# A change to a kernel

A Trainium2 kernel in raw Bass. Each change is traced through the code before it is run; then its result is given, and at the end why.

## The inputs

From the reference program:

~~~python
D_MODEL = 1024
BATCH = 1
SEQ = 256
DEPTH = 1
CHUNK = 64
D_CONV = 3 * D_MODEL // 4
CONV_WIDTH = 31
D_SSM = D_MODEL // 4
SSM_GROUP = 16
N_SSM_GROUPS = D_SSM // SSM_GROUP
SSM_STATE = 64
D_IN = 2 * D_CONV + D_SSM + 2 * D_MODEL
N_EXPERTS = 32
TOP_K = 4
D_FF_EXPERT = D_MODEL
SWIGLU_LIMIT = 7.0
SWIGLU_ALPHA = 1.702
MOE_BLOCK = 256
NORM_EPS = 1e-6
kernel_name = "hybrid_conformer_s5_moe_block"
_drawn_inputs = setup_inputs
def setup_inputs(seed: int = 0) -> dict:
    key = jax.random.key(seed)
    ks = jax.random.split(key, 32)
    f32 = jnp.float32
    L, D, G, P, H = DEPTH, D_MODEL, N_SSM_GROUPS, SSM_STATE, SSM_GROUP
    E, F = N_EXPERTS, D_FF_EXPERT
    def nrm(k, shape, scale):
        return jax.random.normal(k, shape, f32) * scale
    log_step = jax.random.uniform(ks[9], (L, G), f32, math.log(1e-3), math.log(1e-1))
    a_re = -0.5 + nrm(ks[7], (L, G, P), 0.01)
    a_im = math.pi * jnp.arange(P, dtype=f32)[None, None, :] + nrm(ks[8], (L, G, P), 0.01)
    return {
        "x": nrm(ks[0], (BATCH, SEQ, D), 1.0),
        "norm_mix_g": 1.0 + nrm(ks[1], (L, D), 0.05),
        "w_in": nrm(ks[2], (L, D, D_IN), D ** -0.5),
        "conv_w": nrm(ks[3], (L, CONV_WIDTH, D_CONV), CONV_WIDTH ** -0.5),
        "conv_b": nrm(ks[4], (L, D_CONV), 0.02),
        "conv_ln_g": 1.0 + nrm(ks[5], (L, D_CONV), 0.05),
        "conv_ln_b": nrm(ks[6], (L, D_CONV), 0.02),
        "w_conv_out": nrm(ks[10], (L, D_CONV, D), D_CONV ** -0.5),
        "ssm_a_re": a_re,
        "ssm_a_im": a_im,
        "ssm_log_step": log_step,
        "ssm_b_re": nrm(ks[11], (L, G, P, H), (2 * H) ** -0.5),
        "ssm_b_im": nrm(ks[12], (L, G, P, H), (2 * H) ** -0.5),
        "ssm_c_re": nrm(ks[13], (L, G, H, P), (2 * P) ** -0.5),
        "ssm_c_im": nrm(ks[14], (L, G, H, P), (2 * P) ** -0.5),
        "ssm_d": nrm(ks[15], (L, D_SSM), 1.0),
        "w_ssm_glu": nrm(ks[16], (L, D_SSM, D_SSM), D_SSM ** -0.5),
        "b_ssm_glu": nrm(ks[17], (L, D_SSM), 0.02),
        "w_ssm_out": nrm(ks[18], (L, D_SSM, D), D_SSM ** -0.5),
        "w_out": nrm(ks[19], (L, D, D), D ** -0.5),
        "norm_ffn_g": 1.0 + nrm(ks[20], (L, D), 0.05),
        "w_router": nrm(ks[21], (L, D, E), D ** -0.5),
        "b_router": nrm(ks[22], (L, E), 0.01),
        "w_gate_up": nrm(ks[23], (L, E, D, 2 * F), D ** -0.5),
        "b_gate_up": nrm(ks[24], (L, E, 2 * F), 0.02),
        "w_down": nrm(ks[25], (L, E, F, D), F ** -0.5),
        "b_down": nrm(ks[26], (L, E, D), 0.02),
        "norm_final_g": 1.0 + nrm(ks[27], (D,), 0.05),
    }
def setup_inputs(seed=0):
    import zlib
    import numpy as np
    out = dict(_drawn_inputs(seed))
    spreads = {}
    factors = {'conv_ln_b': 2.916,
     'ssm_a_re': 64.0,
     'b_ssm_glu': 7.726,
     'b_gate_up': 5.38,
     'b_down': 6.171,
     'ssm_a_im': 2.75,
     'ssm_b_re': 4.07,
     'ssm_b_im': 5.884,
     'ssm_c_re': 3.614,
     'ssm_c_im': 3.244}
    for name, (base, spread) in spreads.items():
        noise = np.random.default_rng([zlib.crc32(name.encode()), seed]).standard_normal(out[name].shape)
        drawn = base * np.exp(spread * noise) if base else spread * noise
        out[name] = __import__('jax').numpy.asarray(drawn.astype(out[name].dtype))
    for name, factor in factors.items():
        out[name] = (out[name] * factor).astype(out[name].dtype)
    return out
~~~

## The kernel

This version passes the check below. Parts that the changes do not touch are left out, as marked.

~~~python
import numpy as np
import concourse.bass as bass
from concourse import mybir
from contextlib import ExitStack
F32 = mybir.dt.float32
BF16 = mybir.dt.bfloat16
I32 = mybir.dt.int32
U32 = mybir.dt.uint32
ALU = mybir.AluOpType
ACT = mybir.ActivationFunctionType
AX = mybir.AxisListType
D = 1024
T = 256
TT = T // 128
KD = D // 128
DC = 768
KC = DC // 128
W = 31
DS = 256
G, P, H = 16, 64, 16
ST = G * P // 128
E = 32
TOPK = 4
FF = 1024
CAP = 64
MORE = T // CAP - 1
EPS = 1e-6
CH = 2048
SLOTS = 24
PER = 12
NCH = 15
WRING = 6
ORDER = [3, 0, 4, 1, 6, 5, 2] + list(range(7, 15))
TWO_PI = 6.283185307179586
C1 = 6.28125
C2 = float(np.float32(np.round((TWO_PI - C1) * 2 ** 20) / 2 ** 20))
C3 = float(TWO_PI - C1 - C2)
ROUND = 12582912.0
SCAN_TAPS = 4
WARM = 4, 8
LEVELS = 8
BLOCK_STEPS = 15
AGAIN_STEPS = 6
MORE_STEPS = MORE * BLOCK_STEPS + AGAIN_STEPS
def build(nc, x, norm_mix_g, w_in, conv_w, conv_b, conv_ln_g, conv_ln_b, w_conv_out,
          ssm_a_re, ssm_a_im, ssm_log_step, ssm_b_re, ssm_b_im, ssm_c_re, ssm_c_im, ssm_d,
          w_ssm_glu, b_ssm_glu, w_ssm_out, w_out, norm_ffn_g, w_router, b_router,
          w_gate_up, b_gate_up, w_down, b_down, norm_final_g, out):
    with ExitStack() as ctx:
        def sb(name, shape, dt=F32):
            return ctx.enter_context(nc.sbuf_tensor(name, shape, dt))
        def sem(name):
            return ctx.enter_context(nc.semaphore(name))
        ring = sb("ring", [128, SLOTS * CH])
        def at(slot, n, off=0):
            return ring[:, slot * CH + off:slot * CH + off + n]
        def grid(ap, *dims):
            names = "abcd"[:len(dims)]
            sizes = {c: d for c, d in zip(names[1:], dims[1:])}
            return ap.rearrange(f"p ({' '.join(names)}) -> p {' '.join(names)}", **sizes)
        wconv = grid(at(6, 3 * CH), KC, D)
        wssm = grid(at(12, CH), 2, D)
        wout = grid(at(13, 4 * CH), KD, D)
        wglu = grid(at(22, 512, 1536), 2, DS)
        cosT, sinT = grid(at(9, CH), ST, T), grid(at(10, CH), ST, T)
        braw = grid(at(11, 512), 2, 2, 128)
        bu = [grid(at(11, 512, 512 * i), 2, T) for i in range(2)]
        wz = [grid(at(11, 512, 1024 + 512 * i), 2, T) for i in range(2)]
        ygelu, yglu = grid(at(11, 512), 2, T), grid(at(11, 512, 512), 2, T)
        squares = grid(at(17, CH), TT, D)
        gateC = grid(at(17, CH), KD, T)
        gateS = grid(at(18, CH), KD, T)
        tab_tmp = at(18, 1024), at(18, 1024, 1024)
        bias32 = ring[0:96, 16 * CH:17 * CH]
        bT = grid(at(20, 512, 512), 2, 2, 128)
        cT = grid(at(20, 512), 2, 2, 128)
        PADT = T + W - 1
# ... lines 78 to 85 left out
        NX = len(xs)
        h2T = grid(at(18, CH), TT, KD, 128)
        gffn = at(19, D)
        lg = grid(at(20, 64, 1280), TT, E)
# ... lines 90 to 93 left out
        idxf = grid(at(20, 16, 1696), TT, 8)
        pe4 = grid(at(20, 8, 1712), TT, TOPK)
        gmT = ring[0:E, 20 * CH + 1728:20 * CH + 1728 + T]
        wrt = grid(at(19, KD * E, D), KD, E)
        bdown = ring[0:E, 20 * CH:20 * CH + D]
        tri, ones = at(20, 128, 1024), at(20, 128, 1152)
        rows = sb("rows", [128, TT, D])
        x_sb = rows
        area = sb("area", [128, 3584])
        hT = grid(area[:, 0:2048], KD, T)
        uT = grid(area[:, 2048:2560], 2, T)
        q_pool = grid(area[:, 2560:3072], 2, T)
        ones_1, diag = area[:, 2560:2688], grid(area[:, 2688:2944], TT, 128)
        rstd_all = area[:, 3072:3328]
        sig_a = grid(area[:, 3072:3584], 2, T)
        mean, rstdc = area[:, 3072:3328], area[:, 3328:3584]
        gc, sg, lc = area[:, 0:512], area[:, 512:1024], area[:, 1024:1536]
        actT = grid(area[:, 1536:2048], 4, 128)
        hrow, yrow = area[:, 2048:2560], area[:, 2560:3072]
        heT = grid(area[:, 3072:3584], 4, 128)
        ident = sb("ident", [128, 128])
        iota = sb("iota", [128, T], BF16)
        rank = sb("rank", [128, TT, E + 1])
        gate = sb("gate", [128, TT, E + 1])
        pick = sb("pick", [128, TT, CAP])
        spread = sb("spread", [128, TT, 2, CAP])
        spT = sb("spT", [128, 2, TT, 128])
# ... lines 121 to 123 left out
        nums = sb("nums", [1, 2 * E + 1], I32)
        numf = spread[0:1, :, :, :].rearrange("p t d s -> p (t d s)")[:, 0:3 * E + 1]
        late = spread[:, :, :, :].rearrange("p t d s -> p (t d s)")
        par = late[:, 0:54]
        taps = grid(late[:, 54:54 + KC * W], KC, W)
        mag = late[:, 240:248]
        par_rows = ring[0:54, 12 * CH:12 * CH + 128]
        tap_rows = at(22, DC)[0:W, :]
        ssb = grid(at(12, 256, 128), 2, ST, H)
        bbar = grid(at(12, 256, 384), 2, ST, H)
        btmp = grid(at(12, 128, 640), ST, H)
        pw = grid(at(12, LEVELS * 2 * ST, 768), LEVELS, 2, ST)
        brow = ring[0:1, 19 * CH + 1984:19 * CH + 1984 + E]
        sm = sb("sm", [128, 12])
        cld = grid(at(22, 256, 1024), 2, 2, P)
        gmask = at(12, 8, 1000)
        gpairs = at(12, 4, 1008)
        pmask = grid(at(12, 4, 996), 2, 2)
        hmask = at(12, 2, 1016)
        bank = [ctx.enter_context(nc.psum_tensor(f"bank{i}", [128, 512], F32)) for i in range(8)]
        p_ls, p_g, p_cb, p_lg, p_lb = par[:, 0:8], par[:, 8:16], par[:, 16:22], par[:, 22:28], par[:, 28:34]
        p_d, p_bg, p_re, p_im = par[:, 34:36], par[:, 36:38], par[:, 38:46], par[:, 46:54]
        log_steps = ring[0:ST, 12 * CH + 1018:12 * CH + 1020]
        ss, rstd, ss4 = sm[:, 0:2], sm[:, 2:4], sm[:, 4:8]
        top_sum, neg_top = sm[:, 8:10], sm[:, 10:12]
        dt8, th, lrdt, kk, rr, ra, den, t1, t2, fr, fi, pool_tmp = (at(12, ST, 900 + ST * n) for n in range(12))
        x_in = [sem(f"x_in{t}") for t in range(TT)]
# ... lines 151 to 160 left out
        wout_in = sem("wout_in")
        ffn_in = sem("ffn_in")
        down_in = sem("down_in")
        fin_in = sem("fin_in")
        slot_in = [sem(f"slot_in{i}") for i in range(SLOTS)]
        stored = sem("stored")
        dve_own = sem("dve_own")
# ... lines 168 to 216 left out
        x1_pe = sem("x1_pe")
        wout_used = sem("wout_used")
        x1_sq = sem("x1_sq")
        var_h = sem("var_h")
        std_h = sem("std_h")
        h_ready = sem("h_ready")
        h2T_pe = sem("h2T_pe")
        h2T_act = sem("h2T_act")
        h2T_dve = sem("h2T_dve")
        logits_pe = sem("logits_pe")
        top8 = sem("top8")
        probs = sem("probs")
        mask_ready = sem("mask_ready")
        cum_pe = sem("cum_pe")
        gates_ready = sem("gates_ready")
        gmT_pe = sem("gmT_pe")
        gmT_sb = sem("gmT_sb")
        bdown_pe = sem("bdown_pe")
        nums_ready = sem("nums_ready")
        biasb_ready = sem("biasb_ready")
        pick_ready = sem("pick_ready")
        h_pe = sem("h_pe")
# ... lines 239 to 265 left out
        def _(sp):
# ... lines 267 to 276 left out
            def load_win(c):
                if c >= WRING:
                    sp.wait_ge(win_pe, c - WRING + 1)
                sp.dma_start(grid(at(c % WRING, CH), KD, 256),
                             win_v[:, :, ORDER[c] * 256:ORDER[c] * 256 + 256]).then_inc(win_in[c % WRING], 16)
            load_win(0)
# ... lines 283 to 296 left out
            sp.wait_ge(tables, 1)
            sp.wait_ge(dve_f, 1)
            sp.dma_start(wssm, w_ssm_out[0].rearrange("(k p) n -> p k n", p=128)).then_inc(wssm_in, 16)
            def load(e, j, half):
                if j < KD:
                    src, dst = gu_v[e, j], at(half * PER + j, CH)
                else:
                    src, dst = dn_v[e, j - KD], grid(at(half * PER + j, CH), 2, D)
                sp.dma_start(dst, src).then_inc(slot_in[half * PER + j], 16)
            sp.wait_ge(y_pe, ST)
            sp.dma_start(gffn, norm_ffn_g.to_broadcast([128, D])).then_inc(ffn_in, 16)
            sp.dma_start(wrt, w_router[0].rearrange("(k p) n -> p k n", p=128)).then_inc(ffn_in, 16)
            sp.dma_start(brow, b_router).then_inc(ffn_in, 16)
            sp.dma_start(bdown, b_down[0]).then_inc(down_in, 16)
            sp.wait_ge(states, ST)
            load(1, 11, 1)
            load(0, 9, 0)
            load(0, 10, 0)
            def load_over_win(js):
                for j in js:
                    sp.wait_ge(win_pe, NCH - WRING + (j - (NCH - WRING)) % WRING + 1)
                    load(0, j, 0)
            load_over_win((3, 4, 5, 0))
            sp.wait_ge(biasb_ready, 1)
            sp.dma_start(wout, w_out[0].rearrange("(k p) n -> p k n", p=128)).then_inc(wout_in, 16)
# ... lines 322 to 325 left out
            load(0, 11, 0)
            load(1, 0, 1)
            sp.wait_ge(conv_pe, 4)
            for j in (6, 7, 8):
                load(0, j, 0)
            load(1, 9, 1)
            for j in (1, 2, 3, 4):
                sp.wait_ge(wout_used, j)
                load(1, j, 1)
            load(1, 5, 1)
            sp.wait_ge(logits_pe, TT)
            load(1, 6, 1)
            load(1, 7, 1)
            sp.wait_ge(bdown_pe, 1)
            sp.wait_ge(pick_ready, 1)
            load(1, 8, 1)
            sp.wait_ge(nums_ready, 1)
            any_more = sp.value_load(nums[0:1, 2 * E:2 * E + 1], min_val=0, max_val=E)
            with sp.Fori(0, E // 2 - 1) as i:
                for half in range(2):
                    e = i * 2 + half
                    with sp.If(any_more > 0):
                        over = sp.value_load(nums[0:1, bass.ds(e, 1)], min_val=0, max_val=1)
                        with sp.If(over > 0):
                            before = sp.value_load(nums[0:1, bass.ds(e + E, 1)], min_val=0, max_val=E)
                            sp.wait_ge(step, before * MORE_STEPS + MORE_STEPS + 1)
                            sp.sem_inc(passed, 1)
# ... lines 353 to 355 left out
            sp.wait_ge(chunk_used, E * PER - PER)
            sp.dma_start(at(0, D), norm_final_g.unsqueeze(0).to_broadcast([128, D])).then_inc(fin_in, 16)
            for t in range(TT):
                for h in range(2):
# ... lines 360 to 363 left out
        def _(pool):
            own = [0]
            def link(ins):
                own[0] += 1
                ins.then_inc(pool_own, 1)
                pool.wait_ge(pool_own, own[0])
# ... lines 370 to 375 left out
            g.tensor_copy(par_rows[0:ST, :].rearrange("t (g p) -> t g p", g=2),
                          log_steps.unsqueeze(2).to_broadcast([ST, 2, P])).then_inc(ls_rows, 1)
            g.memset(vT[:, :, 0:W - 1], 0.0).then_inc(consts, 1)
            link(g.memset(gmask, 1.0))
# ... lines 380 to 403 left out
            g.iota(iota[:, :], pattern=[[1, T]], base=0, channel_multiplier=0,
                   allow_small_or_imprecise_dtypes=True).then_inc(consts, 1)
            pool.wait_ge(dve_f, 1)
            for ri in range(2):
# ... lines 408 to 415 left out
            for k in range(LEVELS):
                L = 1 << k
# ... lines 418 to 438 left out
            for t in range(ST):
# ... lines 440 to 450 left out
                pool.wait_ge(turned, t + 1)
            g.memset(rank[:, :, E:E + 1], -1.0).then_inc(consts, 1)
            g.memset(gate[:, :, E:E + 1], 0.0).then_inc(consts, 1)
            g.memset(spT[:, :, :, :], 0.0).then_inc(spT_sb, 1)
            pool.wait_ge(y_pe, ST)
            g.memset(ones, 1.0).then_inc(consts, 1)
            link(g.memset(tri, 1.0))
            g.affine_select(out=tri, in_=tri, compare_op=ALU.is_gt, fill=0.0, base=0,
                            pattern=[[1, 128]], channel_multiplier=-1).then_inc(consts, 1)
        @block.scalar
        def _(act):
            s = nc.scalar
            for t in range(TT):
                act.wait_ge(x_in[t], 16)
                s.activation(squares[:, t, :], x_sb[:, t, :], ACT.Square, accum_out=ss[:, t:t + 1]).then_inc(x_sq, 1)
            act.wait_ge(var_x, 1)
            s.activation(rstd, ss, ACT.Sqrt).then_inc(std_x, 1)
            act.wait_ge(params_pe, 1)
            s.activation(par[:, :], bank[7][:, 0:54], ACT.Copy).then_inc(params_sb, 1)
            act.wait_ge(spread_pe, 1)
            s.activation(rstd_all, bank[6][:, 0:T], ACT.Copy).then_inc(rstd_sb, 1)
            act.wait_ge(params_sb, 1)
            s.activation(dt8, p_ls, ACT.Exp).then_inc(act_dt, 1)
# ... lines 474 to 481 left out
            def take(n):
# ... lines 483 to 489 left out
                elif c == 6:
                    s.activation(uT, grid(src, 2, T), ACT.Copy).then_inc(win_act, 1)
                elif c < 11:
                    s.activation(gateC[:, 2 * (c - 7):2 * (c - 7) + 2, :], grid(src, 2, T), ACT.Sigmoid).then_inc(win_act, 1)
                else:
                    s.activation(gateS[:, 2 * (c - 11):2 * (c - 11) + 2, :], grid(src, 2, T), ACT.Sigmoid).then_inc(win_act, 1)
            def bu_copy(t):
                act.wait_ge(bu_pe, t + 1)
                if t >= 2:
                    act.wait_ge(turned, t - 1)
                s.activation(bu[t % 2], grid(bank[t % 2][:, :], 2, T), ACT.Copy).then_inc(bu_sb, 1)
            take(0)
            act.wait_ge(rawT_pe, 1)
            s.activation(cT, grid(bank[0][:, :], 2, 2, 128), ACT.Copy).then_inc(rawT_sb, 1)
            take(2)
            act.wait_ge(rawT_pe, 2)
            s.activation(bT, grid(bank[1][:, :], 2, 2, 128), ACT.Copy).then_inc(rawT_sb, 1)
            take(4)
            take(5)
# ... lines 509 to 521 left out
            for k in range(KC):
                act.wait_ge(centred, k + 1)
                s.activation(silu[:, k, :], conv[:, k, :], ACT.Square).then_inc(conv_sq, 1)
            take(14)
            act.wait_ge(glu_pe, 1)
            for m in range(2):
                s.activation(uT[:, m, :], bank[2][:, m * T:m * T + T], ACT.Sigmoid, bias=p_bg[:, m:m + 1]).then_inc(glu_sig, 1)
            act.wait_ge(var_c, 1)
            s.activation(rstdc, rstdc, ACT.Sqrt).then_inc(std_c, 1)
            for k in range(KC):
                act.wait_ge(scaled, k + 1)
                s.activation(silu[:, k, :], conv[:, k, :], ACT.Silu, scale=p_lg[:, k:k + 1], bias=p_lb[:, k:k + 1])\
                    .then_inc(silu_ready, 1)
            for t in range(TT):
                if t == 0:
                    act.wait_ge(x1_pe, 1)
                else:
                    act.wait_ge(wout_used, 4)
                for h in range(2):
                    last = s.activation(area[:, 512 * h + 1024 * t:512 * h + 1024 * t + 512], bank[2 * t + h][:, :], ACT.Square,
                                        accum_out=ss4[:, 2 * t + h:2 * t + h + 1])
                last.then_inc(x1_sq, 1)
                act.wait_ge(var_h, t + 1)
                s.activation(rstd[:, t:t + 1], ss[:, t:t + 1], ACT.Sqrt).then_inc(std_h, 1)
                act.wait_ge(h2T_pe, 2 * t + 1)
                s.activation(h2T[:, t, 0:4, :], grid(bank[4 + 2 * t][:, :], 4, 128), ACT.Copy).then_inc(h2T_act, 1)
            for t in range(TT):
                act.wait_ge(top8, t + 1)
                s.activation(pe4[:, t, :], v8[:, t, 0:TOPK], ACT.Exp, bias=neg_top[:, t:t + 1],
                             accum_out=top_sum[:, t:t + 1]).then_inc(probs, 1)
            act.wait_ge(gmT_pe, 1)
            s.activation(gmT, bank[7][0:E, 0:T], ACT.Copy).then_inc(gmT_sb, 1)
            def h_row_copy():
                return s.activation(hrow, bank[6][:, :], ACT.Copy)
            def h_T_copy():
                return s.activation(heT, grid(bank[7][:, :], 4, 128), ACT.Copy)
            def a_T_copy():
                return s.activation(actT, grid(bank[4][:, :], 4, 128), ACT.Copy)
            def y_row_copy():
                return s.activation(yrow, bank[6][:, :], ACT.Copy)
            def sigmoid():
                return s.activation(sg, gc, ACT.Sigmoid, scale=1.702)
            def spread_copy():
                s.activation(spT[0:64, 0, :, :], grid(bank[5][0:64, 0:T], 2, 128), ACT.Copy)
                return s.activation(spT[64:128, 1, :, :], grid(bank[5][64:128, 0:T], 2, 128), ACT.Copy)
            act.wait_ge(h_pe, 1)
            h_row_copy().then_inc(h_row, 1)
            act.wait_ge(hT_pe, 1)
# ... lines 570 to 572 left out
            with act.Fori(0, E // 2) as i:
                for half in range(2):
                    e = i * 2 + half
                    act.wait_ge(g_clip, e + 1)
                    sigmoid().then_inc(g_sig, 1)
                    act.wait_ge(h_pe, e + 2)
                    h_row_copy().then_inc(h_row, 1)
                    act.wait_ge(aT_pe, e + 1)
# ... lines 581 to 587 left out
                    with act.If(any_more > 0):
                        over = act.value_load(nums[0:1, bass.ds(e, 1)], min_val=0, max_val=1)
                        with act.If(over > 0):
                            before = act.value_load(nums[0:1, bass.ds(e + E, 1)], min_val=0, max_val=E)
# ... lines 592 to 612 left out
            for t in range(TT):
# ... lines 614 to 618 left out
                act.wait_ge(var_f, t + 1)
                s.activation(rstd[:, t:t + 1], ss[:, t:t + 1], ACT.Sqrt).then_inc(std_f, 1)
        @block.vector
        def _(dve):
            v = nc.vector
            own = [0]
            def link(ins):
                own[0] += 1
                ins.then_inc(dve_own, 1)
                dve.wait_ge(dve_own, own[0])
            def var_of_sum(n):
                return v.tensor_scalar(ss, ss, 1.0 / n, EPS, ALU.mult, ALU.add)
# ... lines 631 to 635 left out
            for t in range(TT):
                v.tensor_scalar(diag[:, t, :], ident[:, :], rstd[:, t:t + 1], None, ALU.mult).then_inc(diag_ready, 1)
            dve.wait_ge(params_sb, 1)
            dve.wait_ge(rstd_sb, 1)
# ... lines 640 to 645 left out
            link(v.tensor_scalar(kk, th, 1.0 / TWO_PI, ROUND, ALU.mult, ALU.add))
            v.tensor_scalar(kk, kk, -ROUND, None, ALU.add).then_inc(dve_th, 1)
            dve.wait_ge(dve_th, 1)
            link(v.scalar_tensor_tensor(rr, kk, -C1, th, ALU.mult, ALU.add))
# ... lines 650 to 680 left out
            def gated(j):
                n = ORDER.index(j)
                dve.wait_ge(win_pe, n + 1)
                dve.wait_ge(win_act, (1, 2, 4)[j])
                v.tensor_tensor(vT[:, 2 * j:2 * j + 2, W - 1:PADT], sig_a, grid(bank[4 + n % 4][:, :], 2, T),
                                ALU.mult).then_inc(win_dve, 1)
                dve.wait_ge(win_dve, j + 1)
# ... lines 688 to 746 left out
            dve.wait_ge(std_c, 1)
            link(v.reciprocal(rstdc, rstdc))
            dve.wait_ge(centred, KC)
            for k in range(KC):
# ... lines 751 to 768 left out
            def row_var(t):
                link(v.tensor_tensor(ss[:, t:t + 1], ss4[:, 2 * t:2 * t + 1], ss4[:, 2 * t + 1:2 * t + 2], ALU.add))
                return v.tensor_scalar(ss[:, t:t + 1], ss[:, t:t + 1], 1.0 / D, EPS, ALU.mult, ALU.add)
            def normed(t, dst, g, ready):
                link(v.reciprocal(rstd[:, t:t + 1], rstd[:, t:t + 1]))
                for h in range(2):
                    c = slice(h * 512, h * 512 + 512)
                    last = v.scalar_tensor_tensor(dst[:, c], bank[2 * t + h][:, :], rstd[:, t:t + 1], g[:, c], ALU.mult, ALU.mult)
                    last.then_inc(ready, 1)
            dve.wait_ge(ffn_in, 48)
            dve.wait_ge(consts, 4)
            selv = sel.rearrange("p (t k) e -> p t k e", t=TT)
            for t in range(TT):
                dve.wait_ge(x1_sq, t + 1)
                row_var(t).then_inc(var_h, 1)
                dve.wait_ge(std_h, t + 1)
                normed(t, rows[:, t, :], gffn, h_ready)
                dve.wait_ge(h2T_pe, 2 * t + 2)
                v.tensor_copy(h2T[:, t, 4:8, :], grid(bank[5 + 2 * t][:, :], 4, 128)).then_inc(h2T_dve, 1)
                dve.wait_ge(logits_pe, t + 1)
                link(v.tensor_copy(lg[:, t, :], bank[4 + 2 * t][:, 0:E]))
                link(v.max(out=v8[:, t, :], in_=lg[:, t, :]))
                v.tensor_scalar(neg_top[:, t:t + 1], v8[:, t, 0:1], -1.0, None, ALU.mult).then_inc(top8, 1)
                link(v.max_index(out=idx8[:, t, :], in_max=v8[:, t, :], in_values=lg[:, t, :]))
                link(v.tensor_copy(idxf[:, t, :], idx8[:, t, :]))
                link(v.tensor_tensor(selv[:, t], iota[:, 0:E].unsqueeze(1).to_broadcast([128, TOPK, E]),
                                     idxf[:, t, 0:TOPK].unsqueeze(2).to_broadcast([128, TOPK, E]), ALU.is_equal))
                v.tensor_reduce(mask[:, t, :], selv[:, t].rearrange("p k e -> p e k"), AX.X, ALU.add).then_inc(mask_ready, 1)
            dve.wait_ge(probs, TT)
            link(v.reciprocal(top_sum, top_sum))
            for t in range(TT):
                last = v.tensor_scalar(pe4[:, t, :], pe4[:, t, :], top_sum[:, t:t + 1], None, ALU.mult)
            link(last)
            dve.wait_ge(mask_ready, TT)
            for t in range(TT):
                last = v.tensor_tensor(selv[:, t], selv[:, t], pe4[:, t, :].unsqueeze(2).to_broadcast([128, TOPK, E]), ALU.mult)
            link(last)
            for t in range(TT):
                last = v.tensor_reduce(gate[:, t, 0:E], selv[:, t].rearrange("p k e -> p e k"), AX.X, ALU.add)
            last.then_inc(gates_ready, 1)
            dve.wait_ge(cum_pe, 1)
            link(v.scalar_tensor_tensor(rank[:, :, 0:E], grid(bank[5][:, 0:TT * E], TT, E), 1.0, mask, ALU.add, ALU.mult))
            link(v.tensor_scalar(rank[:, :, 0:E], rank[:, :, 0:E], -1.0, None, ALU.add))
            def picks(e, slot, buf):
                for t in range(TT):
                    v.tensor_scalar(pick[:, t, :], slot, rank[:, t, bass.ds(e, 1)], None, ALU.is_equal)
                return v.tensor_copy(onehot[:, buf, :], esel[:, bass.ds(e, 1)].to_broadcast([96, CAP]))
            def spreads(e, slot):
                both = slot.unsqueeze(1).to_broadcast([128, 2, CAP])
                for t in range(TT):
                    last = v.tensor_scalar(spread[:, t, :, :], both, rank[:, t, bass.ds(e, 1)], gate[:, t, bass.ds(e, 1)],
                                           ALU.is_equal, ALU.mult)
                return last
            def clip_gate():
                return v.tensor_scalar(gc, bank[4][:, :], 7.0, None, ALU.min)
            def clip_lin():
                return v.tensor_scalar(lc, bank[5][:, :], 7.0, -7.0, ALU.min, ALU.max)
            def lin_times_gate():
                return v.scalar_tensor_tensor(lc, lc, 1.0, gc, ALU.add, ALU.mult)
            def times_sigmoid():
                return v.tensor_tensor(lc, lc, sg, ALU.mult)
            first = iota[:, 0:CAP]
            picks(0, first, 0).then_inc(pick_ready, 1)
            over_f, upto, before_f = numf[:, 0:E], numf[:, E + 1:2 * E + 1], numf[:, 2 * E + 1:3 * E + 1]
            link(v.tensor_scalar(over_f, bank[5][0:1, 2 * E:3 * E], float(CAP), None, ALU.is_gt))
            link(v.tensor_tensor_scan(upto, over_f, over_f, 0.0, ALU.add, ALU.bypass))
            link(v.tensor_tensor(before_f, upto, over_f, ALU.subtract))
# ... lines 836 to 841 left out
            with dve.Fori(0, E // 2) as i:
                for half in range(2):
                    e = i * 2 + half
                    dve.wait_ge(h_pe, e + 1)
                    picks(e + 1, first, 1 - half).then_inc(pick_ready, 1)
                    dve.wait_ge(chunk_used, e * PER + KD)
                    clip_gate().then_inc(g_clip, 1)
                    clip_lin().then_inc(lin_ready, 1)
# ... lines 850 to 855 left out
                    with dve.If(any_more > 0):
                        over = dve.value_load(nums[0:1, bass.ds(e, 1)], min_val=0, max_val=1)
                        with dve.If(over > 0):
                            before = dve.value_load(nums[0:1, bass.ds(e + E, 1)], min_val=0, max_val=E)
                            with dve.Fori(0, MORE) as b:
# ... lines 861 to 863 left out
                                picks(e, slot, half)
                                spreads(e, slot).then_inc(step, 1)
                                dve.wait_ge(step, o + 7)
                                clip_lin()
# ... lines 868 to 885 left out
        def _(pe):
# ... lines 887 to 901 left out
            ACT_TAKES = {n: i + 1 for i, n in enumerate([0, 2, 4, 5] + list(range(7, NCH)))}
            DVE_TAKES = {1: 1, 3: 2, 6: 3}
            def freed(n):
                if n in DVE_TAKES:
                    pe.wait_ge(win_dve, DVE_TAKES[n])
                else:
                    pe.wait_ge(win_act, ACT_TAKES[n])
# ... lines 909 to 921 left out
            def raw_transpose(raw, b):
                for ct in range(2):
                    for ri in range(2):
                        last = tr(bank[b][:, (2 * ct + ri) * 128:(2 * ct + ri) * 128 + 128], raw[:, ct, ri, :], ident[:, :])
                last.then_inc(rawT_pe, 1)
            def bu_mm(t):
                if t >= 2:
                    pe.wait_ge(bu_sb, t - 1)
                r = slice(t % 4 * 32, t % 4 * 32 + 32)
                for ri in range(2):
                    last = mm(bank[t % 2][:, ri * T:ri * T + T], bT[r, t // 4, ri, :], uT[r, t // 4, :], start=True, stop=True)
                last.then_inc(bu_pe, 1)
            def y_mm(t):
                pe.wait_ge(states, t + 1)
                r = slice(t % 4 * 32, t % 4 * 32 + 32)
                for ri in range(2):
                    last = mm(bank[3][r, t // 4 * T:t // 4 * T + T], cT[:, t // 4, ri, r], xs[t % NX][:, ri, :],
                              start=(ri == 0), stop=(ri == 1))
                last.then_inc(y_pe, 1)
# ... lines 941 to 992 left out
            for j in range(4):
# ... lines 994 to 996 left out
                for m in range(2):
                    c = (2 * j + m) * 128
                    for k in range(2):
                        last = mm(bank[b][:, m * T:m * T + T], wssm[:, k, c:c + 128], yglu[:, k, :],
                                  start=(k == 0), stop=(k == 1))
                last.then_inc(ssm_pe, 1)
            pe.wait_ge(wconv_in, 16)
            for j in range(4):
                freed(11 + j if j else 12)
                if j == 0:
                    freed(14)
                for m in range(2):
                    c = (2 * j + m) * 128
                    for k in range(KC):
                        if j == 0 and m == 0:
                            pe.wait_ge(silu_ready, k + 1)
                        last = mm(bank[4 + j][:, m * T:m * T + T], wconv[:, k, c:c + 128], silu[:, k, :],
                                  start=(k == 0), stop=(k == KC - 1))
                last.then_inc(conv_pe, 1)
                if j == 1:
                    pe.wait_ge(ssm_gated, 4)
                    for n in range(4):
                        mm(bank[n][:, :], ident[:, :], x_sb[:, n // 2, n % 2 * 512:n % 2 * 512 + 512], start=True, stop=False)
            def h2_transposes(t):
                for k in range(KD):
                    pe.wait_ge(h_ready, 2 * t + k // 4 + 1)
                    last = tr(bank[4 + 2 * t + k // 4][:, k % 4 * 128:k % 4 * 128 + 128],
                              rows[:, t, k * 128:k * 128 + 128], ident[:, :])
                    if k % 4 == 3:
                        last.then_inc(h2T_pe, 1)
            def logits(t):
                pe.wait_ge(h2T_act, t + 1)
                pe.wait_ge(h2T_dve, t + 1)
                for k in range(KD):
                    mm(bank[4 + 2 * t][:, 0:E], h2T[:, t, k, :], wrt[:, k, :], start=(k == 0), stop=False)
                mm(bank[4 + 2 * t][:, 0:E], ones[0:1, :], brow[:, :], start=False, stop=True).then_inc(logits_pe, 1)
            def stay_warm(n):
                for _ in range(n):
                    mm(bank[5][:, 0:128], ident[:, :], ident[:, :], start=True, stop=True)
            pe.wait_ge(wout_in, 16)
            pe.wait_ge(ffn_in, 48)
            for t in range(TT):
                for k in range(KD):
                    pe.wait_ge(mixed, k // 2 + 1)
                    for h in range(2):
                        last = mm(bank[2 * t + h][:, :], gateC[:, k, t * 128:t * 128 + 128], wout[:, k, h * 512:h * 512 + 512],
                                  start=False, stop=(k == KD - 1))
                    if t == 1 and k % 2:
                        last.then_inc(wout_used, 1)
                    if (t, k) == (1, 3):
                        h2_transposes(0)
                    if (t, k) == (1, 5):
                        logits(0)
                if t == 0:
                    last.then_inc(x1_pe, 1)
            stay_warm(WARM[0])
            h2_transposes(1)
            logits(1)
            stay_warm(WARM[1])
            pe.wait_ge(consts, 8)
            pe.wait_ge(mask_ready, TT)
            mm(bank[5][:, 0:E], tri, mask[:, 0, :], start=True, stop=True)
            mm(bank[5][:, E:2 * E], ones, mask[:, 0, :], start=True, stop=False)
            mm(bank[5][:, E:2 * E], tri, mask[:, 1, :], start=False, stop=True)
            mm(bank[5][0:1, 2 * E:3 * E], ones[:, 0:1], mask[:, 0, :], start=True, stop=False)
            mm(bank[5][0:1, 2 * E:3 * E], ones[:, 0:1], mask[:, 1, :], start=False, stop=True).then_inc(cum_pe, 1)
            pe.wait_ge(gates_ready, 1)
            for t in range(TT):
                last = tr(bank[7][0:E, t * 128:t * 128 + 128], gate[:, t, 0:E], ident[:, :])
            last.then_inc(gmT_pe, 1)
            def down_bias(n):
                return mm(bank[n][:, :], gmT[:, n // 2 * 128:n // 2 * 128 + 128], bdown[:, n % 2 * 512:n % 2 * 512 + 512],
                          start=False, stop=False, skip_group_check=True)
            def gather():
                for t in range(TT):
                    for h in range(2):
                        last = mm(bank[6][64 * h:64 * h + 64, :], pick[:, t, :], rows[:, t, h * 512:h * 512 + 512],
                                  start=(t == 0), stop=(t == TT - 1))
                return last
            def transposes(src, b):
                for m in range(4):
                    last = tr(bank[b][:, m * 128:m * 128 + 128], src[:, m * 128:m * 128 + 128], ident[:, :])
                return last
            def spread_transposes():
                for t in range(TT):
                    last = tr(bank[5][:, t * 128:t * 128 + 128], spread[:, t, :, :].rearrange("p a b -> p (a b)"), ident[:, :])
                return last
            def gate_up(half, buf, part=None, uses=None):
                ks = range(KD) if part is None else range(4 * part, 4 * part + 4)
                for b in range(2 if 0 in ks else 0):
                    for h in range(2):
                        mm(bank[4 + b][64 * h:64 * h + 64, :], onehot[:, buf, :], biasb[:, (2 * b + h) * 512:(2 * b + h + 1) * 512],
                           start=True, stop=False)
                for k in ks:
                    if uses is not None:
                        pe.wait_ge(slot_in[half * PER + k], uses)
                    w = at(half * PER + k, CH)
                    for b in range(2):
                        for h in range(2):
                            last = mm(bank[4 + b][64 * h:64 * h + 64, :], heT[:, k % 4, k // 4 * 64:k // 4 * 64 + 64],
                                      w[:, b * FF + h * 512:b * FF + h * 512 + 512], start=False, stop=(k == KD - 1))
                    if uses is not None:
                        last.then_inc(chunk_used, 1)
                return last
            def down(half, uses=None):
                for k in range(KD):
                    if uses is not None and k % 2 == 0:
                        pe.wait_ge(slot_in[half * PER + KD + k // 2], uses)
                    w = grid(at(half * PER + KD + k // 2, CH), 2, D)
                    for h in range(2):
                        last = mm(bank[6][64 * h:64 * h + 64, :], actT[:, k % 4, k // 4 * 64:k // 4 * 64 + 64],
                                  w[:, k % 2, h * 512:h * 512 + 512], start=(k == 0), stop=(k == KD - 1))
                    if uses is not None and k % 2:
                        last.then_inc(chunk_used, 1)
                return last
            def scatter():
                for n in range(4):
                    last = mm(bank[n][:, :], spT[:, n % 2, n // 2, :], yrow, start=False, stop=False, skip_group_check=True)
                return last
            pe.wait_ge(gmT_sb, 1)
            pe.wait_ge(down_in, 16)
            down_bias(0)
            down_bias(1)
            pe.wait_ge(pick_ready, 1)
            gather().then_inc(h_pe, 1)
            down_bias(2)
            pe.wait_ge(h_row, 1)
            pe.wait_ge(nums_ready, 1)
            transposes(hrow, 7).then_inc(hT_pe, 1)
            down_bias(3).then_inc(bdown_pe, 1)
            any_more = pe.value_load(nums[0:1, 2 * E:2 * E + 1], min_val=0, max_val=E)
            with pe.Fori(0, E // 2) as i:
                for half in range(2):
                    e = i * 2 + half
                    pe.wait_ge(h_T, e + 1)
                    pe.wait_ge(spT_sb, e + 1)
                    gate_up(half, half, 0, i * 16 + 16)
                    pe.wait_ge(pick_ready, e + 2)
                    pe.wait_ge(y_row, e + 1)
                    gather().then_inc(h_pe, 1)
                    gate_up(half, half, 1, i * 16 + 16)
                    scatter()
# ... lines 1139 to 1146 left out
                    with pe.If(any_more > 0):
                        over = pe.value_load(nums[0:1, bass.ds(e, 1)], min_val=0, max_val=1)
                        with pe.If(over > 0):
                            before = pe.value_load(nums[0:1, bass.ds(e + E, 1)], min_val=0, max_val=E)
                            pe.wait_ge(y_row, e + 2)
                            pe.sem_inc(passed, 1)
                            with pe.Fori(0, MORE) as b:
# ... lines 1154 to 1156 left out
                                pe.wait_ge(step, o + 2)
                                gather().then_inc(step, 1)
                                pe.wait_ge(step, o + 4)
                                transposes(hrow, 7)
# ... lines 1161 to 1170 left out
                            pe.wait_ge(step, a + 2)
                            gather().then_inc(step, 1)
                            pe.wait_ge(step, a + 4)
                            transposes(hrow, 7).then_inc(step, 1)
# ... lines 1175 to 1182 left out
_INS = ["x", "norm_mix_g", "w_in", "conv_w", "conv_b", "conv_ln_g", "conv_ln_b", "w_conv_out",
# ... lines 1184 to 1186 left out
def kernel(**inputs):
    import concourse.bacc as bacc
    from concourse.bass_utils import run_bass_kernel_spmd
    nc = bacc.Bacc("TRN2", target_bir_lowering=False, num_devices=1, dynamic_dma_scratch_size=64)
    arrays = {n: np.ascontiguousarray(inputs[n]) for n in _INS}
    args = [nc.dram_tensor(n, arrays[n].shape, F32, kind="ExternalInput").ap() for n in _INS]
    out = nc.dram_tensor("out", (1, T, D), F32, kind="ExternalOutput").ap()
    build(nc, *args, out)
    r = run_bass_kernel_spmd(nc, [arrays], core_ids=[0])
    return r.results[0]["out"]
~~~

## The check

Each version is built for the chip and then run in the instruction-level simulator with its race detector on. The run must end, and the outputs must be finite and agree with the reference within bounds. A version can fail by a data race, a semaphore race, a deadlock, NaN or inf, wrong values, a read of memory that it has not written, or a refusal by the build. The simulator fills memory that was never written with NaN and refuses most reads of bytes that still belong to an earlier tile.

## Change 1, to the kernel above

~~~diff
--- before.py
+++ after.py
@@ -37,7 +37,7 @@
 C3 = float(TWO_PI - C1 - C2)
 ROUND = 12582912.0
 SCAN_TAPS = 4
-WARM = 4, 8
+WARM = 2, 4
 LEVELS = 8
 BLOCK_STEPS = 15
 AGAIN_STEPS = 6
@@ -133,7 +133,7 @@
         bbar = grid(at(12, 256, 384), 2, ST, H)
         btmp = grid(at(12, 128, 640), ST, H)
         pw = grid(at(12, LEVELS * 2 * ST, 768), LEVELS, 2, ST)
-        brow = ring[0:1, 19 * CH + 1984:19 * CH + 1984 + E]
+        brow = at(19, E, 1984)
         sm = sb("sm", [128, 12])
         cld = grid(at(22, 256, 1024), 2, 2, P)
         gmask = at(12, 8, 1000)
@@ -306,7 +306,7 @@
             sp.wait_ge(y_pe, ST)
             sp.dma_start(gffn, norm_ffn_g.to_broadcast([128, D])).then_inc(ffn_in, 16)
             sp.dma_start(wrt, w_router[0].rearrange("(k p) n -> p k n", p=128)).then_inc(ffn_in, 16)
-            sp.dma_start(brow, b_router).then_inc(ffn_in, 16)
+            sp.dma_start(brow, b_router.to_broadcast([128, E])).then_inc(ffn_in, 16)
             sp.dma_start(bdown, b_down[0]).then_inc(down_in, 16)
             sp.wait_ge(states, ST)
             load(1, 11, 1)
@@ -537,15 +537,15 @@
                     act.wait_ge(x1_pe, 1)
                 else:
                     act.wait_ge(wout_used, 4)
-                for h in range(2):
-                    last = s.activation(area[:, 512 * h + 1024 * t:512 * h + 1024 * t + 512], bank[2 * t + h][:, :], ACT.Square,
-                                        accum_out=ss4[:, 2 * t + h:2 * t + h + 1])
-                last.then_inc(x1_sq, 1)
+                for h in (1, 0):
+                    if h == 0:
+                        act.wait_ge(h_ready, 2 * t + 1)
+                    s.activation(area[:, 512 * h + 1024 * t:512 * h + 1024 * t + 512], bank[2 * t + h][:, :], ACT.Square,
+                                 accum_out=ss4[:, 2 * t + h:2 * t + h + 1]).then_inc(x1_sq, 1)
+                act.wait_ge(h2T_pe, 2 * t + 1)
+                s.activation(h2T[:, t, 0:4, :], grid(bank[4 + 2 * t][:, :], 4, 128), ACT.Copy).then_inc(h2T_act, 1)
                 act.wait_ge(var_h, t + 1)
                 s.activation(rstd[:, t:t + 1], ss[:, t:t + 1], ACT.Sqrt).then_inc(std_h, 1)
-                act.wait_ge(h2T_pe, 2 * t + 1)
-                s.activation(h2T[:, t, 0:4, :], grid(bank[4 + 2 * t][:, :], 4, 128), ACT.Copy).then_inc(h2T_act, 1)
-            for t in range(TT):
                 act.wait_ge(top8, t + 1)
                 s.activation(pe4[:, t, :], v8[:, t, 0:TOPK], ACT.Exp, bias=neg_top[:, t:t + 1],
                              accum_out=top_sum[:, t:t + 1]).then_inc(probs, 1)
@@ -779,14 +779,23 @@
             dve.wait_ge(consts, 4)
             selv = sel.rearrange("p (t k) e -> p t k e", t=TT)
             for t in range(TT):
-                dve.wait_ge(x1_sq, t + 1)
+                if t == 0:
+                    dve.wait_ge(x1_pe, 1)
+                else:
+                    dve.wait_ge(wout_used, 4)
+                for h in range(2):
+                    if h == 1:
+                        dve.wait_ge(x1_sq, 2 * t + 1)
+                    c = slice(h * 512, h * 512 + 512)
+                    v.tensor_tensor(rows[:, t, c], gffn[:, c], bank[2 * t + h][:, :], ALU.mult).then_inc(h_ready, 1)
+                dve.wait_ge(x1_sq, 2 * t + 2)
                 row_var(t).then_inc(var_h, 1)
-                dve.wait_ge(std_h, t + 1)
-                normed(t, rows[:, t, :], gffn, h_ready)
                 dve.wait_ge(h2T_pe, 2 * t + 2)
                 v.tensor_copy(h2T[:, t, 4:8, :], grid(bank[5 + 2 * t][:, :], 4, 128)).then_inc(h2T_dve, 1)
+                dve.wait_ge(std_h, t + 1)
+                link(v.reciprocal(rstd[:, t:t + 1], rstd[:, t:t + 1]))
                 dve.wait_ge(logits_pe, t + 1)
-                link(v.tensor_copy(lg[:, t, :], bank[4 + 2 * t][:, 0:E]))
+                link(v.scalar_tensor_tensor(lg[:, t, :], bank[4 + 2 * t][:, 0:E], rstd[:, t:t + 1], brow, ALU.mult, ALU.add))
                 link(v.max(out=v8[:, t, :], in_=lg[:, t, :]))
                 v.tensor_scalar(neg_top[:, t:t + 1], v8[:, t, 0:1], -1.0, None, ALU.mult).then_inc(top8, 1)
                 link(v.max_index(out=idx8[:, t, :], in_max=v8[:, t, :], in_values=lg[:, t, :]))
@@ -794,24 +803,18 @@
                 link(v.tensor_tensor(selv[:, t], iota[:, 0:E].unsqueeze(1).to_broadcast([128, TOPK, E]),
                                      idxf[:, t, 0:TOPK].unsqueeze(2).to_broadcast([128, TOPK, E]), ALU.is_equal))
                 v.tensor_reduce(mask[:, t, :], selv[:, t].rearrange("p k e -> p e k"), AX.X, ALU.add).then_inc(mask_ready, 1)
-            dve.wait_ge(probs, TT)
-            link(v.reciprocal(top_sum, top_sum))
-            for t in range(TT):
-                last = v.tensor_scalar(pe4[:, t, :], pe4[:, t, :], top_sum[:, t:t + 1], None, ALU.mult)
-            link(last)
-            dve.wait_ge(mask_ready, TT)
-            for t in range(TT):
-                last = v.tensor_tensor(selv[:, t], selv[:, t], pe4[:, t, :].unsqueeze(2).to_broadcast([128, TOPK, E]), ALU.mult)
-            link(last)
-            for t in range(TT):
-                last = v.tensor_reduce(gate[:, t, 0:E], selv[:, t].rearrange("p k e -> p e k"), AX.X, ALU.add)
-            last.then_inc(gates_ready, 1)
+                dve.wait_ge(probs, t + 1)
+                link(v.reciprocal(top_sum[:, t:t + 1], top_sum[:, t:t + 1]))
+                link(v.tensor_scalar(pe4[:, t, :], pe4[:, t, :], top_sum[:, t:t + 1], None, ALU.mult))
+                dve.wait_ge(mask_ready, t + 1)
+                link(v.tensor_tensor(selv[:, t], selv[:, t], pe4[:, t, :].unsqueeze(2).to_broadcast([128, TOPK, E]), ALU.mult))
+                v.tensor_reduce(gate[:, t, 0:E], selv[:, t].rearrange("p k e -> p e k"), AX.X, ALU.add).then_inc(gates_ready, 1)
             dve.wait_ge(cum_pe, 1)
             link(v.scalar_tensor_tensor(rank[:, :, 0:E], grid(bank[5][:, 0:TT * E], TT, E), 1.0, mask, ALU.add, ALU.mult))
             link(v.tensor_scalar(rank[:, :, 0:E], rank[:, :, 0:E], -1.0, None, ALU.add))
             def picks(e, slot, buf):
                 for t in range(TT):
-                    v.tensor_scalar(pick[:, t, :], slot, rank[:, t, bass.ds(e, 1)], None, ALU.is_equal)
+                    v.tensor_scalar(pick[:, t, :], slot, rank[:, t, bass.ds(e, 1)], rstd[:, t:t + 1], ALU.is_equal, ALU.mult)
                 return v.tensor_copy(onehot[:, buf, :], esel[:, bass.ds(e, 1)].to_broadcast([96, CAP]))
             def spreads(e, slot):
                 both = slot.unsqueeze(1).to_broadcast([128, 2, CAP])
@@ -1028,8 +1031,8 @@
                 pe.wait_ge(h2T_act, t + 1)
                 pe.wait_ge(h2T_dve, t + 1)
                 for k in range(KD):
-                    mm(bank[4 + 2 * t][:, 0:E], h2T[:, t, k, :], wrt[:, k, :], start=(k == 0), stop=False)
-                mm(bank[4 + 2 * t][:, 0:E], ones[0:1, :], brow[:, :], start=False, stop=True).then_inc(logits_pe, 1)
+                    last = mm(bank[4 + 2 * t][:, 0:E], h2T[:, t, k, :], wrt[:, k, :], start=(k == 0), stop=(k == KD - 1))
+                last.then_inc(logits_pe, 1)
             def stay_warm(n):
                 for _ in range(n):
                     mm(bank[5][:, 0:128], ident[:, :], ident[:, :], start=True, stop=True)
@@ -1060,7 +1063,7 @@
             mm(bank[5][:, E:2 * E], tri, mask[:, 1, :], start=False, stop=True)
             mm(bank[5][0:1, 2 * E:3 * E], ones[:, 0:1], mask[:, 0, :], start=True, stop=False)
             mm(bank[5][0:1, 2 * E:3 * E], ones[:, 0:1], mask[:, 1, :], start=False, stop=True).then_inc(cum_pe, 1)
-            pe.wait_ge(gates_ready, 1)
+            pe.wait_ge(gates_ready, TT)
             for t in range(TT):
                 last = tr(bank[7][0:E, t * 128:t * 128 + 128], gate[:, t, 0:E], ident[:, :])
             last.then_inc(gmT_pe, 1)
@@ -1113,17 +1116,17 @@
                 for n in range(4):
                     last = mm(bank[n][:, :], spT[:, n % 2, n // 2, :], yrow, start=False, stop=False, skip_group_check=True)
                 return last
+            pe.wait_ge(pick_ready, 1)
+            gather().then_inc(h_pe, 1)
             pe.wait_ge(gmT_sb, 1)
             pe.wait_ge(down_in, 16)
             down_bias(0)
-            down_bias(1)
-            pe.wait_ge(pick_ready, 1)
-            gather().then_inc(h_pe, 1)
-            down_bias(2)
             pe.wait_ge(h_row, 1)
             pe.wait_ge(nums_ready, 1)
             transposes(hrow, 7).then_inc(hT_pe, 1)
-            down_bias(3).then_inc(bdown_pe, 1)
+            for n in range(1, 4):
+                last = down_bias(n)
+            last.then_inc(bdown_pe, 1)
             any_more = pe.value_load(nums[0:1, 2 * E:2 * E + 1], min_val=0, max_val=E)
             with pe.Fori(0, E // 2) as i:
                 for half in range(2):
~~~

### Trace

1. The hunks, in order.
- `WARM` becomes `2, 4`: fewer dummy matmuls into `bank[5]`.
- `brow` grows from one partition to `at(19, E, 1984)`, slot 19, columns 1984 to 2015, 128 partitions.
- The `brow` DMA broadcasts `b_router`; `ffn_in` still reaches 48.
- ACT squares halves in order 1, 0, counting `x1_sq` per half and waiting on `h_ready`; the `h2T` copy precedes the Sqrt, and Exp joins the same loop.
- DVE writes `rows` as `gffn` times bank with no `rstd`, scales the logits by `rstd` and adds `brow`, and forms the gates per t.
- `picks` multiplies by `rstd`.
- `logits` drops the bias matmul, so `logits_pe` rides on the last k.
- PE waits `gates_ready` for TT = 2.
- The first `gather` moves ahead of `gmT_sb`, and three `down_bias` calls follow the transposes.

2. `WARM`. `stay_warm` writes `bank[5][:, 0:128]`. The first call follows `logits(0)`, which waited `h2T_dve` 1, so the DVE copy out of `bank[5]` has completed. The second follows `logits(1)`; t = 1 uses banks 6 and 7. The counts carry no semaphore. Closed.

3. Does the ACT and DVE exchange on banks 0 to 3 collide or stall? At t = 0 both pass `x1_pe` 1. ACT squares bank 1 (`x1_sq` 1) while DVE multiplies bank 0 (`h_ready` 1). DVE then waits `x1_sq` 1 and takes bank 1; ACT waits `h_ready` 1 and takes bank 0. At t = 1, after `wout_used` 4, ACT takes bank 3 (`x1_sq` 3) and DVE bank 2 (`h_ready` 3), then they swap. DVE's waits are 1, 2, 3, 4, and ACT's are 1 and 3. The two engines never hold one bank together. For t = 0, PE is meanwhile in banks 2 and 3. The square outputs end at area column 2047, before `hrow`. Closed.

4. Can the reordered loops deadlock? For t = 0, `h2_transposes(0)` needs `h_ready` 1 and 2, both given before DVE's `h2T_pe` 2 wait. ACT needs `h2T_pe` 1, then `var_h` 1, which DVE increments before its own `h2T_pe` wait. `logits(0)` needs `h2T_act` 1 and `h2T_dve` 1, both issued without needing logits. DVE then needs `std_h` 1 and `logits_pe` 1, gives `top8` 1, and later waits `probs` 1, which ACT gives after `top8` 1. PE reaches `wout_used` 4 without needing `probs`. For t = 1 the thresholds are `h_ready` 3 and 4, `h2T_pe` 3 and 4, `logits_pe` 2, `top8` 2, `probs` 2, each with the same producer. No cycle appears.

5. Is the arithmetic kept? Logits of unnormalised rows are multiplied by `rstd` per token, then the bias is added; `picks` gives `rstd` where the slot equals the rank, so `gather` normalises. The reciprocal of `rstd[:, t:t + 1]` is linked before either use. The two pointer scalars in `picks` are both fp32, satisfying the Trainium skill's VectorE rule that two [P, 1] scalars share a dtype. `scalar_tensor_tensor` reads only `bank[4 + 2 * t]` from PSUM; `brow` and `rstd` are in SBUF. Values close.

6. Does the wider `brow` live long enough? Formerly the PE matmul with `ones[0:1, :]` read it, and that matmul itself raised `logits_pe`. Now the reader is DVE:
`dve.wait_ge(logits_pe, t + 1)`
`link(v.scalar_tensor_tensor(lg[:, t, :], bank[4 + 2 * t][:, 0:E], rstd[:, t:t + 1], brow, ...))`
so the read comes after `logits_pe`. SP has
`sp.wait_ge(logits_pe, TT)`
`load(1, 6, 1)`
`load(1, 7, 1)`.
For `load(1, 7, 1)`, half = 1 and j = 7: `dst = at(1 * 12 + 7, CH)`, slot 19, columns 0 to 2047, all partitions. That covers 1984 to 2015.

7. Is any other order hidden between the two? For t = 0: `logits_pe` reaches 2 only after `logits(1)`, which waits `h2T_dve` 2. DVE issues that copy after the t = 0 logits read, whose `link` waited for completion. So the t = 0 read of `brow` is ordered before the load.
For t = 1: `logits_pe` becomes 2, and that one event releases both SP's load and DVE's read of `brow`. SP's preceding waits (`wout_used` 4, then `logits_pe` 2) say nothing of the read. The later `bdown_pe` and `pick_ready` waits stand before `load(1, 8, 1)`, after the slot 19 DMA has been issued. The DMA's increment goes to `slot_in[19]`, which PE awaits for expert 1, not DVE. The Trainium skill's architecture page says engines run in parallel and order only through semaphores; here none orders this pair. The other residents of slot 19 are safe: `gffn` is read before `h_ready` 4 and `wrt` by the matmuls before `logits_pe` 2.

8. Is the DMA's latency a protection? The DMA page puts first byte on the SP path near 0.6 µs, so DVE may in practice read first and get the right bias. That is timing, not an order, and a race detector needs no bad value.

9. The remaining places. `gates_ready` totals 2, and PE waits 2 before reading `gate`. `gather` into `bank[6]` waits `pick_ready` 1, which DVE gives after its linked read of `bank[6]` logits. `transposes(hrow, 7)` still follows `gmT_sb`, so ACT has left `bank[7]`; ACT copies `gmT` before waiting `h_pe`, and PE issues `gather` without `gmT_sb`, so no cycle forms. `bdown_pe` is raised by the last `down_bias`, covering `gmT` and `bdown` in slot 20 before `load(1, 8, 1)`. The earlier tenants of slot 19 near column 1984 are partly in left-out lines, so nothing is claimed there.

10. Weighing: waits, banks and values close. One fault stands on every schedule: the t = 1 DVE read of `brow` and the slot 19 write of `load(1, 7, 1)` are both released by `logits_pe` 2 with nothing between them. The forecast is a data race reported in SBUF on slot 19.

Verdict before the run: it fails with a data race (chance of passing: 4 in 100).

### Result

The version failed with a data race.

~~~text
RaceCondition: Single-core race (core 0)
WRITE(ring) without proper synchronization with prior op READ(ring) which is DVE instruction #339, but this WRITE is only synchronized with DVE instructions through #337. The current op is SDMA packets on HWDGE queue of SP (qSPDynamicHW) engines 0,1,2,3,4,5,6,7,8,9,10,11,12,13,14,15 (#64 on engine 0).
Prior Instruction I-1737 : DVE TensorScalarPtr wait:S[logits_pe]>=2 out=[dt.float32@ring_set+42272:[[49152, 128], [1, 32]]] in=[dt.float32@bank6_set:[[512, 128], [1, 32]], dt.float32@sm_set+3:[[12, 128], [1, 1]], dt.float32@ring_set+40896:[[49152, 128], [1, 32]]] op0=AluOpType.mult reverse0=False op1=AluOpType.add reverse1=False apply_transpose=False is_tensor_scalar_addr=False is_scalar_tensor_tensor=True is_tensor_tensor_scan=False negate_second_output=False  update:S[dve_own]++1
Current Instruction I-144 :  SP DMACopy out=[dt.float32@ring_set+38912:[[49152, 128], [1, 2048]]] in=[dt.float32@w_gate_up_set+3932160:[[2048, 128], [1, 2048]]] queue=qSPDynamicHW mode=Copy oob_is_err=True cce_op=AluOpType.bypass single_packet=False ant_dge_precooked=True  update:S[slot_in19]+=16
~~~

## Trying a fix

Step 7 found this. DVE #339 is the t = 1 read of `brow` at ring offset 40896; SP's write is `load(1, 7, 1)`, offset 38912 plus 2048 columns. SP knows DVE only through #337, the `h2T` copy. The load needs a wait on a signal DVE gives after the read.

~~~diff
--- before.py
+++ after.py
@@ -336,4 +336,5 @@
             sp.wait_ge(logits_pe, TT)
             load(1, 6, 1)
+            sp.wait_ge(top8, TT)
             load(1, 7, 1)
             sp.wait_ge(bdown_pe, 1)
~~~

`top8` 2 comes from a DVE instruction after the linked `brow` read at t = 1, so the slot 19 load is now ordered behind it. The producers of `top8` 2 need no load that SP issues afterwards, so no cycle appears; no count changes. The remaining risk is a second fault hidden behind the first, above all in the earlier `gather` or the two-scalar `picks`; the printed waits cover both. Chance of passing: 89 in 100.

The patched version passed the check.

The run confirms that `top8` 2 orders the `brow` read before the slot 19 load and that no second fault shows, though the patched version was not run on a chip. The patch cures the fault and keeps the whole change. It gives up the overlap of that load with DVE's t = 1 read, `v.max` and `neg_top` write. Moving `load(1, 7, 1)` below the `pick_ready` wait would also order it.

## Why change 1 failed

The deciding rule is in the Trainium skill's architecture page: engines run in parallel and only semaphores order them. Before the change the reader of `brow` was the matmul that itself raised `logits_pe`, so the same load was safe. A chip is exposed too: weights could replace the bias for the second token tile. DMA latency near 0.6 µs may hide it, but orders nothing.

The trace in hindsight. The forecast before the first run was right, for the right cause. Steps 6 and 7 decided it: slot 19, columns 1984 to 2015, and `logits_pe` 2 releasing both sides. The first run confirms the pair and the tile, t = 1.

Step 9 left the earlier tenants of slot 19 open because their lines are left out. The patched version passes with the same `brow` placement, so the check finds no fault there, nor in the banks, waits and values of steps 2 to 5. That holds for the simulator.

To carry over. When a read of a reused buffer moves to another engine, check each later overwrite's wait: a semaphore that the old reader raised on completion may now only start the new reader.
